# A change to a kernel

A Trainium2 kernel in raw Bass for eight cores. Each change is traced through the code before it is run; then its result is given, and at the end why.

## The reference

~~~python
import jax, jax.numpy as jnp
from jax import lax
import numpy as np
D_MODEL = 1024
BATCH = 8
SEQ = 4096
DEPTH = 4
N_META = 16
N_MIXERS = 3
D_FF = 2816
NORMS_PER_LAYER = 6
RMS_EPS = 1e-6
CONV_WIDTH = 3
GLA_HEADS = 4
GLA_DK = D_MODEL // 2
GLA_DV = D_MODEL
GLA_HK = GLA_DK // GLA_HEADS
GLA_HV = GLA_DV // GLA_HEADS
GLA_RANK = 16
GLA_GATE_NORMALIZER = 16.0
GLA_CHUNK = 64
GLA_IN = 2 * GLA_DK + 2 * GLA_DV + GLA_RANK
SB_HEADS = 16
SB_HEAD_DIM = D_MODEL // SB_HEADS
SB_BLOCK = 128
N_A = (DEPTH + 2) // 3
N_B = (DEPTH + 1) // 3
N_C = DEPTH // 3
kernel_name = 'hybrid_conv_gla_stickbreaking_macaron'
def rmsnorm(x, g):
    xf = x.astype(jnp.float32)
    xf = xf * lax.rsqrt(jnp.mean(xf * xf, axis=-1, keepdims=True) + RMS_EPS)
    return (xf * g.astype(jnp.float32)).astype(x.dtype)
def swiglu(x, w_in, w_out):
    gate, up = jnp.split(x @ w_in, 2, axis=-1)
    return (jax.nn.silu(gate) * up) @ w_out
def short_conv_mixer(x, w_in, conv_w, w_out):
    L = x.shape[1]
    b, c, h = jnp.split(x @ w_in, 3, axis=-1)
    u = c * h
    up = jnp.pad(u, ((0, 0), (CONV_WIDTH - 1, 0), (0, 0)))
    conv = sum(conv_w[tap] * up[:, tap:tap + L] for tap in range(CONV_WIDTH))
    return (b * conv) @ w_out
def gla_mixer(x, w_in, w_gate_up, b_gate, norm_g, w_out):
    Bsz, L, _ = x.shape
    f32 = jnp.float32
    q, k, v, g, a = jnp.split(x @ w_in, [GLA_DK, 2 * GLA_DK, 2 * GLA_DK + GLA_DV, 2 * GLA_DK + 2 * GLA_DV], axis=-1)
    log_a = jax.nn.log_sigmoid((a @ w_gate_up + b_gate).astype(f32)) / GLA_GATE_NORMALIZER
    pad = GLA_CHUNK - N_META
    padf = lambda t: jnp.pad(t.astype(f32), ((0, 0), (pad, 0), (0, 0)))
    q, k, v, log_a = padf(q) * (GLA_HK ** -0.5), padf(k), padf(v), padf(log_a)
    n_chunks = (L + pad) // GLA_CHUNK
    def chunked(t, hd):
        return t.reshape(Bsz, n_chunks, GLA_CHUNK, GLA_HEADS, hd).transpose(1, 0, 3, 2, 4)
    qc, kc, vc = chunked(q, GLA_HK), chunked(k, GLA_HK), chunked(v, GLA_HV)
    bc = jnp.cumsum(chunked(log_a, GLA_HK), axis=3)
    causal = jnp.tril(jnp.ones((GLA_CHUNK, GLA_CHUNK), bool))[:, :, None]
    def step(S, inp):
        qi, ki, vi, bi = inp
        diff = bi[:, :, :, None, :] - bi[:, :, None, :, :]
        decay = jnp.exp(jnp.where(causal, diff, -jnp.inf))
        att = jnp.einsum('bhtd,bhsd,bhtsd->bhts', qi, ki, decay)
        o = jnp.einsum('bhts,bhsv->bhtv', att, vi) + jnp.einsum('bhtd,bhdv->bhtv', qi * jnp.exp(bi), S)
        b_last = bi[:, :, -1:, :]
        S = jnp.exp(b_last[:, :, 0, :, None]) * S + jnp.einsum('bhsd,bhsv->bhdv', ki * jnp.exp(b_last - bi), vi)
        return S, o
    S0 = jnp.zeros((Bsz, GLA_HEADS, GLA_HK, GLA_HV), f32)
    _, o = lax.scan(step, S0, (qc, kc, vc, bc))
    o = o.transpose(1, 0, 3, 2, 4).reshape(Bsz, n_chunks * GLA_CHUNK, GLA_HEADS, GLA_HV)[:, pad:]
    o = rmsnorm(o, norm_g).reshape(Bsz, L, GLA_DV).astype(x.dtype)
    return (o * jax.nn.silu(g)) @ w_out
def stick_breaking_mixer(x, w_in, w_out):
    Bsz, L, _ = x.shape
    f32 = jnp.float32
    q, k, v = jnp.split(x @ w_in, 3, axis=-1)
    heads = lambda t: t.reshape(Bsz, L, SB_HEADS, SB_HEAD_DIM).transpose(0, 2, 1, 3)
    q = heads(q).astype(f32) * (SB_HEAD_DIM ** -0.5)
    k, v = heads(k).astype(f32), heads(v)
    bounds = [(0, N_META)] + [(N_META + i * SB_BLOCK, N_META + (i + 1) * SB_BLOCK)
                              for i in range((L - N_META) // SB_BLOCK)]
    outs = []
    for t0, t1 in bounds:
        z = jnp.einsum('bhtd,bhsd->bhts', q[:, :, t0:t1], k[:, :, :t1])
        strict = jnp.arange(t1)[None, :] < jnp.arange(t0, t1)[:, None]
        log_1m = jnp.where(strict, jax.nn.log_sigmoid(-z), 0.0)
        tail = lax.cumsum(log_1m, axis=3, reverse=True) - log_1m
        w = jnp.where(strict, jnp.exp(jax.nn.log_sigmoid(z) + tail), 0.0)
        outs.append(jnp.einsum('bhts,bhsd->bhtd', w.astype(v.dtype), v[:, :, :t1]))
    o = jnp.concatenate(outs, axis=2).transpose(0, 2, 1, 3).reshape(Bsz, L, D_MODEL)
    return o @ w_out
def setup_inputs(seed: int = 0) -> dict:
    key = jax.random.key(seed)
    ks = jax.random.split(key, 16)
    f32 = jnp.float32
    nrm = lambda kk, shape, fan_in: jax.random.normal(kk, shape, f32) * (fan_in ** -0.5)
    return {
        'x': jax.random.normal(ks[0], (BATCH, SEQ, D_MODEL), f32),
        'meta_tokens': jax.random.normal(ks[1], (N_META, D_MODEL), f32),
        'norm_gains': 1.0 + 0.05 * jax.random.normal(ks[2], (DEPTH, NORMS_PER_LAYER, D_MODEL), f32),
        'ffn_w_in': nrm(ks[3], (DEPTH, 2, D_MODEL, 2 * D_FF), D_MODEL),
        'ffn_w_out': nrm(ks[4], (DEPTH, 2, D_FF, D_MODEL), D_FF),
        'conv_w_in': nrm(ks[5], (N_A, D_MODEL, 3 * D_MODEL), D_MODEL),
        'conv_w': nrm(ks[6], (N_A, CONV_WIDTH, D_MODEL), CONV_WIDTH),
        'conv_w_out': nrm(ks[7], (N_A, D_MODEL, D_MODEL), D_MODEL),
        'gla_w_in': nrm(ks[8], (N_B, D_MODEL, GLA_IN), D_MODEL),
        'gla_w_gate_up': nrm(ks[9], (N_B, GLA_RANK, GLA_DK), GLA_RANK),
        'gla_b_gate': 0.1 * jax.random.normal(ks[10], (N_B, GLA_DK), f32),
        'gla_norm': 1.0 + 0.05 * jax.random.normal(ks[11], (N_B, GLA_HV), f32),
        'gla_w_out': nrm(ks[12], (N_B, GLA_DV, D_MODEL), GLA_DV),
        'sb_w_in': nrm(ks[13], (N_C, D_MODEL, 3 * D_MODEL), D_MODEL),
        'sb_w_out': nrm(ks[14], (N_C, D_MODEL, D_MODEL), D_MODEL),
    }
def reference(x, meta_tokens, norm_gains, ffn_w_in, ffn_w_out, conv_w_in, conv_w, conv_w_out,
              gla_w_in, gla_w_gate_up, gla_b_gate, gla_norm, gla_w_out, sb_w_in, sb_w_out):
    Bsz = x.shape[0]
    meta = jnp.broadcast_to(meta_tokens[None].astype(x.dtype), (Bsz, N_META, D_MODEL))
    h = jnp.concatenate([meta, x], axis=1)
    for i in range(DEPTH):
        g = norm_gains[i]
        h = h + 0.5 * rmsnorm(swiglu(rmsnorm(h, g[0]), ffn_w_in[i, 0], ffn_w_out[i, 0]), g[1])
        kind, j = i % N_MIXERS, i // N_MIXERS
        u = rmsnorm(h, g[2])
        if kind == 0:
            m = short_conv_mixer(u, conv_w_in[j], conv_w[j], conv_w_out[j])
        elif kind == 1:
            m = gla_mixer(u, gla_w_in[j], gla_w_gate_up[j], gla_b_gate[j], gla_norm[j], gla_w_out[j])
        else:
            m = stick_breaking_mixer(u, sb_w_in[j], sb_w_out[j])
        h = h + rmsnorm(m, g[3])
        h = h + 0.5 * rmsnorm(swiglu(rmsnorm(h, g[4]), ffn_w_in[i, 1], ffn_w_out[i, 1]), g[5])
    return h[:, N_META:]
~~~

## The kernel

This version passes the check below. Parts that the changes do not touch are left out, as marked.

~~~python
# ... lines 1 to 3 stand in the diff
import concourse.mybir as mybir
from concourse.bass_utils import run_bass_kernel_spmd
F32 = mybir.dt.float32
BF16 = mybir.dt.bfloat16
ALU = mybir.AluOpType
AF = mybir.ActivationFunctionType
D = 1024
DFF = 2816
NMETA = 16
# ... lines 13 to 21 stand in the diff
        self.rd = []
# ... lines 23 to 28 stand in the diff
class Graph:
    def __init__(self, nc):
        self.nc = nc
        self.ops = []
# ... lines 33 to 38 stand in the diff
        o.eng = eng
        o.calls = calls
        o.seq = len(self.ops)
        o.key = self.pos if self.key is None else self.key
        if self.key is None and eng in ("act", "dve", "pool"):
            o.key -= self.BONUS
        o.dur = dur
        o.lat = lat
        o.nbytes = nbytes
        o.buf = buf
        o.waited = False
        deps = set()
        for b in r:
            deps.update(b.w)
        for b in w:
            if b.w or b.rd:
                b.prev = b.w + b.rd
            deps.update(b.prev)
            b.w = [o]
            b.rd = []
        for b in wp:
            if b.rd:
                b.prev = b.w + b.rd
                b.w = []
                b.rd = []
            deps.update(b.prev)
            b.w.append(o)
        for b in r:
            b.rd.append(o)
        deps.discard(o)
        if after is not None:
            deps.add(after)
        o.deps = deps
        self.ops.append(o)
# ... lines 73 to 90 stand in the diff
    def schedule(self):
        ops = self.ops
# ... lines 93 to 101 left out
        free = {e: 0.0 for e in ENGS}
        dmafree = 0.0
# ... lines 104 to 108 left out
        while len(order) < n:
# ... lines 110 to 121 left out
            while f and f[0][0] <= t:
                _, k, s = heapq.heappop(f)
                heapq.heappush(av[e], (k, s))
            _, s = heapq.heappop(av[e])
# ... lines 126 to 133 stand in the diff
                o.fin = t + o.dur + o.lat
            order.append(o)
# ... lines 136 to 148 left out
    def emit(self):
# ... lines 150 to 153 left out
        for e in ENGS[:4]:
            esem[e] = len(sems)
            sems.append(nc.alloc_semaphore("e_" + e))
        bufsem = {}
        for o in order:
            if o.eng == "sp" and o.buf.sem is None:
                o.buf.sem = len(sems)
                sems.append(nc.alloc_semaphore("d_%s_%d" % (o.buf.name, len(sems))))
# ... lines 162 to 165 left out
        for o in order:
# ... lines 167 to 169 left out
            for d in o.deps:
                if d.eng == "pe" and e == "pe":
                    continue
                s, v = (d.buf.sem, d.val) if d.eng == "sp" else (esem[d.eng], d.val)
# ... lines 174 to 187 left out
            waits.append(out)
# ... lines 189 to 203 left out
        for o, ws in zip(order, waits):
            eng = E[o.eng]
            tg = [(sems[s], d.val if d.eng == "sp" else d.cnt) for s, d in ws]
# ... lines 207 to 214 left out
            if o.eng == "sp":
                ins.then_inc(sems[o.buf.sem], 16)
            elif o.waited:
                ins.then_inc(sems[esem[o.eng]], 1)
        last = {}
        for o in order:
            if o.eng == "sp":
                last[o.buf.sem] = o.val
# ... lines 223 to 227 left out
def build(L, phases=None, plan_only=False):
    NP = L + NMETA
    NT = L // 512
# ... lines 231 to 234 left out
        return nc.dram_tensor(name, list(shape), F32, kind="ExternalInput").ap()
    x_d = din("x", (L, D))
    meta_d = din("meta_tokens", (NMETA, D))
    gains_d = din("norm_gains", (4, 6, D))
# ... lines 239 to 251 left out
    KINDS = []
# ... lines 253 to 257 left out
    def idram(name, shape, dt=BF16):
        return nc.dram_tensor(name, list(shape), dt, kind="Internal").ap()
# ... lines 260 to 263 left out
        T = Tile()
        T.t = t
        T.t0 = 512 * t
        T.n = 512 if t < NT - 1 else 528
        T.blocks = [(i, 128 * i, 128) for i in range(4)]
        T.splits = [(0, 512)]
        T.chains = [(T.t0, 256), (T.t0 + 256, 256)]
# ... lines 271 to 275 left out
    NB = 4 * NT + 1
    NKB = 2 * NT + 1
    h_d = idram("h_scr", [NB, 128, D], F32)
# ... lines 279 to 284 stand in the diff
        if off is None:
            off = cur[0]
# ... lines 287 to 293 stand in the diff
    identf = full(at("identf", (32, 32), F32))
    Ub = full(at("Ub", (128, 128), BF16))
# ... lines 296 to 299 left out
    stt = full(at("stt", (128, 64), F32))
    halo = full(at("halo", (128, 2, 8, 2), F32))
# ... lines 302 to 308 stand in the diff
    hid = full(at("hid", (128, 22, 528), BF16))
# ... lines 310 to 316 stand in the diff
        cur[0] = X0
    region()
# ... lines 319 to 330 stand in the diff
    kg = [full(at("kg%d" % i, (128, 4, 128), BF16)) for i in range(2)]
    kdT = full(at("kdT", (128, 4, 128), BF16))
    kd = [full(at("kd%d" % i, (128, 512), BF16)) for i in range(2)]
    vsb = [full(at("vsb%d" % i, (128, D), BF16)) for i in range(2)]
    sgm = full(at("sgm", (128, D), F32))
    sgt = [full(at("sgt%d" % i, (128, D), F32)) for i in range(2)]
# ... lines 337 to 342 stand in the diff
    tt = [full(at("tt%d" % i, (128, 512), F32)) for i in range(2)]
# ... lines 344 to 352 stand in the diff
    cB = Buf("const")
    gcB = Buf("gcol")
# ... lines 355 to 361 stand in the diff
    hidB = [[Buf("hid%d" % m), Buf("hid%d" % m)] for m in range(22)]
# ... lines 363 to 369 stand in the diff
    stgB = [Buf("stg%d" % i) for i in range(2)]
    hid2B = [[Buf("hid2_%d" % m), Buf("hid2_%d" % m)] for m in range(22)]
    cvoB = [Buf("cvo%d" % i) for i in range(2)]
    convBufs = stgB + cvoB + [x for y in hid2B for x in y]
    wguB, aB, m01B, kdTB, sgmB, ogB = Buf("wgu"), Buf("a"), Buf("m01"), Buf("kdT"), Buf("sgm"), Buf("og")
    SstB = [Buf("Sst") for _ in range(4)]
    SbfB = [[Buf("Sbf") for _ in range(4)] for _ in range(2)]
# ... lines 377 to 385 stand in the diff
        rr[name] = i
        return i % n
    def pe(mms, r, w):
        calls = []
        dur = 0.0
        for kind, a, b, c, st, sp in mms:
            N = int(np.prod(a.shape[1:]))
            if kind == "T":
                calls.append(("transpose", dict(out=a, in_=b, identity=c)))
                dur += 90.0
            else:
                calls.append(("matmul", dict(out=a, lhsT=b, rhs=c, start=st, stop=sp, skip_group_check=True)))
                dur += max(N / 2.4 + 3.0, 90.0)
        return g.op("pe", calls, r=r, w=w, dur=dur, lat=60.0)
    def nfree(ap):
        return int(np.prod(ap.shape[1:]))
    def act(out, in_, func, r, w, wp=(), bias=None, scale=None, accum=None):
        kw = dict(out=out, in_=in_, func=func)
        ex = 0.0
        if bias is not None:
            kw["bias"] = bias
            if not isinstance(bias, float):
                ex = 93.0
        if scale is not None:
            kw["scale"] = scale
        if accum is not None:
            kw["accum_out"] = accum
        if accum is not None:
            ex += 190.0
        return g.op("act", [("activation", kw)], r=r, w=w, wp=wp, dur=nfree(in_) / 1.2 + 60 + ex, lat=130.0)
    def acopy(out, in_, r, w, wp=(), mul=None):
        c = ("copy", dict(out=out, in_=in_)) if mul is None else ("mul", dict(out=out, in_=in_, mul=mul))
        return g.op("act", [c], r=r, w=w, wp=wp, dur=nfree(in_) / 1.2 + 60, lat=180.0)
    def dve(m, r, w, wp=(), n=512, fast=1, extra=0.0, **kw):
        return g.op("dve", [(m, kw)], r=r, w=w, wp=wp, dur=(n / fast + 110) / 0.96 + extra, lat=40.0)
    def pool(m, r, w, wp=(), n=512, rate=2.9, extra=0.0, **kw):
        return g.op("pool", [(m, kw)], r=r, w=w, wp=wp, dur=n * rate + 100 + extra, lat=70.0)
    def dma(out, in_, buf, r=(), w=(), wp=(), after=None):
        nb = int(np.prod(in_.shape)) * mybir.dt.size(in_.dtype)
        nb = max(nb, int(np.prod(out.shape)) * mybir.dt.size(out.dtype))
        return g.op("sp", [("dma_start", dict(out=out, in_=in_))], r=r, w=w, wp=wp, dur=350.0, nbytes=nb, buf=buf, after=after)
    ps = dict(n=8, p=0)
    def bank1():
        i = ps["p"] % ps["n"]
        ps["p"] += 1
        return bank(i), bankB[i]
    def bank2():
        if ps["p"] % 2:
            ps["p"] += 1
        i = ps["p"] % ps["n"]
        ps["p"] += 2
        return pp[i // 2][:, :], [bankB[i], bankB[i + 1]]
# ... lines 438 to 498 left out
    def convert(p, u, engs, dst=None):
# ... lines 500 to 502 left out
        aft = g.lastpe if own else None
# ... lines 504 to 549 left out
    def res_load(dd, db, i):
        if id(db[i]) in rescache:
            s = rescache[id(db[i])]
            return wres[:, s, :], wresB[s]
        s = rot("wres", 24)
# ... lines 555 to 561 stand in the diff
        if p != FIRST:
            return [(h_d[gb, 0:nb, :], 0, nb)], [hB[gb]]
        lo = T.t0 + off
# ... lines 565 to 584 stand in the diff
        k = rot("xn", 2)
        if nb == 128:
            pool("tensor_scalar", [hinB[i], rsB], [xnB[k]], n=1024, rate=1.0, extra=130.0, out=xn[k], in0=hin[i],
                 scalar1=rs, scalar2=1.0, op0=ALU.mult, op1=ALU.mult)
        else:
# ... lines 590 to 617 stand in the diff
            s = grow_ph.index(p)
            rr["grow"] = s
        else:
# ... lines 621 to 638 stand in the diff
                                     in0=hres[i][0:nb, :], in1=tmp[k][0:nb, :], op=ALU.add)
        gb = 4 * T.t + b
        if p != LAST:
            dma(h_d[gb, 0:nb, :], hres[i][0:nb, :], hresB[i], r=[hresB[i]], w=[hB[gb]])
        else:
            lo = T.t0 + off
            a = NMETA if lo == 0 else 0
            dma(out_d[lo + a - NMETA:lo + nb - NMETA, :], hres[i][a:nb, :], hresB[i], r=[hresB[i]], w=[hB[gb]])
    def hb(m, off, n, hB_=None):
        hB_ = hidB if hB_ is None else hB_
        r = []
        if off < 256:
            r.append(hB_[m][0])
        if off + n > 256:
# ... lines 653 to 662 stand in the diff
                mm = []
                for k in range(k0, min(K, k0 + step)):
                    for c in range(2):
                        mm.append(("M", py[0:nb, 512 * c:512 * c + 512], hd[:, k, off:off + nb], wl[k][0][:, 512 * c:512 * c + 512], k == 0, k == K - 1))
                rb = []
                for k in range(k0, min(K, k0 + step)):
                    rb += hb(k, off, nb, hdB) + [wl[k][1]]
# ... lines 670 to 676 stand in the diff
        for q in range(2):
            pe([("M", dst, wap[:, k, 0:m], xs(k), k == 0, k == 7) for k in range(4 * q, 4 * q + 4)], r=[wB] + xB, w=[dB])
    def xB_of(job, c0, n, slot=None):
        bl = (job.T if slot in (None, job.slot) else job.T2).blocks
        return [xnTB[job.slot if slot is None else slot][b] for b, off, nb in bl if off < c0 + n and off + nb > c0]
    def ffn_body(job):
        p, T, s = job.p, job.T, job.slot
        w = weights[p]
        first = p == phases[0] and T.t == 0
        pend = {}
        wl = []
        def get(i):
            if not first:
                return ring_load(w, i)
            if i not in pend:
                a = rot("ring", 8)
                b = rot("ring", 8)
                assert b == a + 1
                u = i // 2
                convert(p, ("in", ffn_in_d[KINDS[p][1], KINDS[p][2]], u), ("dve", "pool", "act"), (ring[:, a:a + 2, :], [ringB[a], ringB[b]]))
                for q, z in ((2 * u, a), (2 * u + 1, b)):
                    pend[q] = (ring[:, z, :].rearrange("p (k n) -> p k n", k=8), ringB[z])
            return pend.pop(i)
        def getres(k):
            if not first:
                return res_load(w.cout, w.coutB, k)
            if ("o", k) not in pend:
                a = rot("wres", 24)
                b = rot("wres", 24)
                assert b == a + 1
                u = [u for u in w.units if u[0] == "row" and u[2] == k // 2][0]
                convert(p, u, ("dve", "pool", "act"), (wres[:, a:a + 2, :], [wresB[a], wresB[b]]))
                rescache[id(w.coutB[k])], rescache[id(w.coutB[k + 1])] = a, b
                pend[("o", k)] = (wres[:, a, :], wresB[a])
                pend[("o", k + 1)] = (wres[:, b, :], wresB[b])
            return pend.pop(("o", k))
        for m in range(22):
# ... lines 714 to 716 left out
            elif not first:
                wu, wuB = get(22 + m)
            else:
# ... lines 720 to 725 stand in the diff
                xs = lambda k: xnT[s][:, k, c0:c0 + n]
# ... lines 727 to 734 left out
                dve("tensor_tensor", [pgB, sgB[i]], [sgB[i]], n=n, out=z, in0=pg[:, 0:n], in1=z, op=ALU.mult)
# ... lines 736 to 742 stand in the diff
        p, T, s = job.p, job.T, job.slot
        w = weights[p]
        ci = 24 + 3 * (KINDS[p][1] // 3)
        hi = KINDS[p][1] // 3
        if T.t == 0:
            pool("memset", [], haloB[hi], n=16, ap=halo[:, hi, :, :], constant=0.0)
        wl = []
# ... lines 750 to 778 left out
        for _ in out_proj(job, 8, wl):
# ... lines 780 to 806 left out
    def gla_body(job):
        p, T, s = job.p, job.T, job.slot
# ... lines 809 to 812 left out
        gr, grB = get_grow(p)
# ... lines 814 to 877 left out
        def mid(b, off, nb):
# ... lines 879 to 893 left out
            pe([("M", pS[:, 256 * h:256 * h + 256], kd[i][0:nb, 128 * h:128 * h + 128], vsb[i][0:nb, 256 * h:256 * h + 256], True, True)
                for h in range(4)], r=[kdB[i], vsbB[i]], w=pSB)
            for h in range(4):
                dve("scalar_tensor_tensor", [SstB[h], eqB[i], pSB[h // 2]], [SstB[h]], n=256, out=Sst[:, h, :], in0=Sst[:, h, :],
# ... lines 898 to 910 stand in the diff
            pt, ptB = bank1()
            ptv = pt.bitcast(BF16).rearrange("p (c t) -> p c t", c=8)
            pe([("T", ptv[:, c, 0:nb], og[0:nb, 128 * c:128 * c + 128], ident[0:nb, 0:nb], 0, 0) for c in range(8)], r=[ogB, cB], w=[ptB])
# ... lines 914 to 921 left out
        bl = T.blocks
# ... lines 923 to 932 left out
    sbx = {}
    def sb_setup():
# ... lines 935 to 947 stand in the diff
        p, T, s = job.p, job.T, job.slot
# ... lines 949 to 976 left out
        for kb, o, npr in kbs_of(T):
            for par in range(2):
# ... lines 979 to 990 left out
                dma(sbx["V"][:, 0:npr, kb, par, :].rearrange("h p f -> p h f"), vv.rearrange("p (h f) -> p h f", h=8), hidB[m][0], r=vB,
                    wp=[sbx["VB"][h][T.t] for h in range(8)])
    def sbo_body(job):
        p, T = job.p, job.T
        w = weights[p]
# ... lines 996 to 1002 stand in the diff
        items = []
        for q0, n in T.chains:
            kmax = (q0 + n - 1) // 256
# ... lines 1006 to 1008 left out
        N = len(items)
# ... lines 1010 to 1013 left out
        AV, AVB = bank(7), bankB[7]
        st = {}
        for i, (q0, n, hp, kb, kmax) in enumerate(items):
            key = k0 + (k1 - k0) * i / N
            while g.pos < key and not sbx.get("flush"):
                yield
            g.key = key
            first, last = kb == kmax, kb == 0
            npr = 128 if kb < 2 * NT else TAIL // 2
# ... lines 1023 to 1032 stand in the diff
                for a, z, wh in ((0, 64, 0), (64, 128, 1)):
                    if kb == 2 * NT:
# ... lines 1035 to 1062 left out
            ti = rot("tt", 2)
            t2 = tt[ti][0:npr, 0:2 * n]
            pool("tensor_tensor", [eeB[ei]], [ttB[ti]], n=2 * n, out=t2.rearrange("p (h n) -> p h n", h=2), in0=e4[:, :, 0, :], in1=e4[:, :, 1, :], op=ALU.add)
# ... lines 1066 to 1088 stand in the diff
    def mmc(n):
        return n / 2.4 + 3
    def job(p, t, part=None):
        jb = Job()
        jb.p, jb.T, jb.part, jb.T2, jb.slot = p, tiles[t], part, None, 0
        kind = KINDS[p][0]
# ... lines 1095 to 1101 stand in the diff
            jb.est, jb.body = 192 * f + 8 * o + tr, conv_body
        elif kind == "gla":
            jb.est, jb.body = 72 * f + 24 * o + tr + len(T.blocks) * 5000, gla_body
# ... lines 1105 to 1108 left out
        jb.pre = part != "O"
        jb.name = (p, t, part)
        return jb
    seq = []
# ... lines 1113 to 1115 left out
        seq = [job(p, t) for p in phases for t in range(NT)]
    else:
        i = phases.index(SB)
        zp = phases[i - 1] if i > 0 else None
        for p in phases[:max(i - 1, 0)]:
            seq += [job(p, t) for t in range(NT)]
        after = phases[i + 1:]
# ... lines 1123 to 1131 left out
        def plan(rho):
            st2 = []
            pos = 0.0
            waited = 0.0
# ... lines 1136 to 1142 stand in the diff
                    if a0[t] is None and bdone[t] is not None and (t == 0 or a1[t - 1] is not None):
                        a0[t] = max(bdone[t], a1[t - 1] if t else 0.0)
                        a1[t] = a0[t] + rho * wts[t]
                cand = []
                hold = NT >= 3 and odone[NT - 1] is None
# ... lines 1148 to 1164 stand in the diff
                    c = min(urgent)
                elif work:
# ... lines 1167 to 1169 left out
                _, _, t, k, _ = c
# ... lines 1171 to 1174 left out
                elif k == "O":
                    jb = job(SB, t, "O")
                    if pos < a1[t]:
                        waited += a1[t] - pos
# ... lines 1179 to 1184 left out
                if k == "Z":
                    zdone[t] = pos
                elif k == "B":
# ... lines 1188 to 1203 stand in the diff
        for jb in st2:
            if jb.part == "O":
                obeg[jb.T.t] = pos
            pos += jb.est
            if jb.part == "B":
                bend[jb.T.t] = pos
        att_win = []
# ... lines 1211 to 1217 stand in the diff
        a_, b_ = seq[i], seq[i + 1]
        if a_ is sbfirst:
# ... lines 1220 to 1238 left out
    pr, prB = hres[0], hresB[0]
# ... lines 1240 to 1243 left out
        pb, pB = bank1()
# ... lines 1245 to 1254 left out
    for i, jb in enumerate(seq):
# ... lines 1256 to 1259 left out
    def need_units(p):
        for q, u in [x for x in bg if x[0] <= p]:
            bg.remove((q, u))
# ... lines 1263 to 1270 stand in the diff
    def run_threads():
        while threads:
# ... lines 1273 to 1281 left out
    g.hook = run_threads
    for i, jb in enumerate(seq):
# ... lines 1284 to 1308 left out
        for _ in jb.body(jb):
# ... lines 1310 to 1312 left out
        if i + 1 < len(seq) and seq[i + 1].pre:
            for _ in pre_gen(seq[i + 1]) if pcur[0] is None else pcur[1]:
                pass
# ... lines 1316 to 1321 stand in the diff
            threads.append((t, attention(jb.T, s, e)))
    g.info = info
    g.schedule()
    g.emit()
    build.graph = g
    return nc
_CACHE = {}
def kernel(**inputs):
    x = np.ascontiguousarray(inputs["x"], dtype=np.float32)
    B, L, _ = x.shape
    key = (L, 12)
    if key not in _CACHE:
# ... lines 1334 to 1343 left out
~~~

## The check

Each version is built for the chip and then run in the instruction-level simulator with its race detector on. The run must end, and the outputs must be finite and agree with the reference within bounds. A version can fail by a data race, a semaphore race, a deadlock, NaN or inf, wrong values, a read of memory that it has not written, or a refusal by the build. The simulator fills memory that was never written with NaN and refuses most reads of bytes that still belong to an earlier tile. The race detector takes semaphore waits and drains, with what follows from them, as order. Queue order serves between TensorE's matmuls and transposes, except in the row-tile case below; on another engine it does not order a compute instruction's write after an earlier compute instruction's read, whatever the distance. It also counts as data races, when nothing orders them, two engines on one PSUM bank and 32-partition quadrant, reads included; two matmuls from different row tiles of one tiling mode into one bank and quadrant; and two Pool instructions in which different Q7 cores both read or both write the same 16 partitions, the cores being counted from each operand's start partition. A wait on an engine's compute instruction covers its earlier compute instructions. Most reads of SBUF or PSUM bytes last written under another tensor's name are refused, padding included.

## Change 1, to the kernel above

~~~diff
--- before.py
+++ after.py
@@ -1,3 +1,4 @@
+import bisect
 import heapq
 import numpy as np
 import concourse.bass as bass
@@ -13,9 +14,13 @@
 EPS = 1e-6
 TAIL = 16
 GLA_ORDER = "TMFO"
+LATE = (5000.0, 6000.0, 9000.0)
+AEND = 16e3
+AHEAD = 25e3
+PL = dict(z=400e3, b=250e3, o=15e3, c=20e3, thru=0, hold=0, rho=0.92)
 ENGS = ("pe", "act", "dve", "pool", "sp")
 class Buf:
-    __slots__ = ("name", "w", "rd", "prev", "sem", "ndma")
+    __slots__ = ("name", "w", "rd", "prev", "sem", "ndma", "lo", "hi")
     def __init__(self, name):
         self.name = name
         self.w = []
@@ -23,6 +28,8 @@
         self.prev = []
         self.sem = None
         self.ndma = 0
+        self.lo = 0
+        self.hi = 1 << 30
 class Op:
     __slots__ = ("eng", "calls", "deps", "key", "seq", "dur", "lat", "nbytes", "buf", "val", "succ", "ndep",
                  "ready", "start", "fin", "idx", "snap", "cnt", "waited")
@@ -33,6 +40,8 @@
         self.pos = 0.0
         self.key = None
         self.lastpe = None
+        self.mainpos = []
+        self.mainpe = []
         self.hook = None
     def op(self, eng, calls, r=(), w=(), wp=(), dur=100.0, lat=60.0, nbytes=0, buf=None, after=None):
         o = Op()
@@ -73,18 +82,23 @@
         if eng == "pe" and self.key is None:
             self.pos += dur
             self.lastpe = o
+            self.mainpos.append(self.pos)
+            self.mainpe.append(o)
             if self.hook is not None:
                 self.hook()
         return o
+    def ago(self, d):
+        i = bisect.bisect_left(self.mainpos, self.pos - d)
+        return self.mainpe[i] if i < len(self.mainpe) and self.pos > d else None
     def alias(self, new, old):
-        prev = []
-        for b in old:
-            prev += b.w + b.rd if (b.w or b.rd) else b.prev
-        prev = list(dict.fromkeys(prev))
         for b in new:
+            prev = []
+            for a in old:
+                if a.lo < b.hi and b.lo < a.hi:
+                    prev += a.w + a.rd if (a.w or a.rd) else a.prev
             b.w = []
             b.rd = []
-            b.prev = prev
+            b.prev = list(dict.fromkeys(prev))
     XLAT = {"pe": 150.0, "act": 80.0, "dve": 80.0, "pool": 80.0, "sp": 60.0}
     SLACK = 0.0
     BONUS = 0.0
@@ -126,8 +140,8 @@
             o = ops[s]
             o.start = t
             if e == "sp":
-                free[e] = t + 350.0
-                dmafree = max(dmafree, t + 350.0) + o.nbytes / 300.0
+                free[e] = t + o.dur
+                dmafree = max(dmafree, t + o.dur) + o.nbytes / 300.0
                 o.fin = dmafree + 1900.0
             else:
                 free[e] = t + o.dur
@@ -279,6 +293,7 @@
     hB = [Buf("h%d" % i) for i in range(NB)]
     base = (nc.sbuf_base + 63) // 64 * 64
     cur = [base]
+    span = {}
     def at(name, shape, dt, off=None):
         f = int(np.prod(shape[1:])) * mybir.dt.size(dt)
         f = (f + 31) // 32 * 32
@@ -287,7 +302,12 @@
             cur[0] += f
             assert cur[0] <= nc.sbuf_usable_end, (name, cur[0])
         t = nc.alloc_sbuf_tensor_at(name, list(shape), dt, offset=off)
+        span[name] = (off, off + f)
         return t
+    def bind(bufs, *names):
+        for b in bufs:
+            b.lo = min(span[n][0] for n in names)
+            b.hi = max(span[n][1] for n in names)
     def full(t):
         return t[tuple(slice(None) for _ in t.shape)]
     ident = full(at("ident", (128, 128), BF16))
@@ -302,7 +322,7 @@
     grow = [full(at("grow%d" % i, (128, D), F32)) for i in range(2)]
     ring = full(at("ring", (128, 8, 1024), BF16))
     wres = full(at("wres", (128, 24, 1024), BF16))
-    hin = [full(at("hin%d" % i, (128, D), F32)) for i in range(2)]
+    hin_ = [full(at("hin%d" % i, (128, D), F32)) for i in range(2)]
     hres = [full(at("hres%d" % i, (128, D), F32)) for i in range(2)]
     xn = [full(at("xn%d" % i, (128, D), BF16)) for i in range(2)]
     xnT = [full(at("xnT%d" % i, (128, 8, 528), BF16)) for i in range(2)]
@@ -310,7 +330,7 @@
     sg = [full(at("sg%d" % i, (128, 528), F32)) for i in range(4)]
     ux = [full(at("ux%d" % i, (128, 530), F32)) for i in range(2)]
     tmp = [full(at("tmp%d" % i, (128, D), F32)) for i in range(2)]
-    junk = [full(at("junk%d" % i, (128, D), BF16)) for i in range(2)]
+    junk = [full(at("junk", (128, D), BF16))]
     X0 = cur[0]
     XEND = nc.sbuf_usable_end
     def region():
@@ -319,12 +339,10 @@
     stg = [full(at("stg%d" % i, (128, 2048), F32)) for i in range(2)]
     hid2 = full(at("hid2", (128, 22, 528), BF16))
     cvo = [full(at("cvo%d" % i, (128, 2, 1024), BF16)) for i in range(2)]
+    conv_end = cur[0]
     region()
-    wgu = full(at("wgu", (32, 512), BF16))
-    a_aug = full(at("a_aug", (32, 528), BF16))
     Sst = full(at("Sst", (128, 4, 256), F32))
     Sbf = [full(at("Sbf%d" % i, (128, 4, 256), BF16)) for i in range(2)]
-    m01 = full(at("m01", (128, 4, 128), BF16))
     Lg = [full(at("Lg%d" % i, (128, 512), BF16)) for i in range(2)]
     eq = [full(at("eq%d" % i, (128, 4, 128), F32)) for i in range(2)]
     qg = [full(at("qg%d" % i, (128, 4, 128), BF16)) for i in range(2)]
@@ -337,6 +355,10 @@
     attT = [full(at("attT%d" % i, (128, 512), BF16)) for i in range(2)]
     og = full(at("og", (128, D), BF16))
     ogT = [full(at("ogT%d" % i, (128, 8, 128), BF16)) for i in range(2)]
+    cur[0] = max(cur[0], conv_end)
+    wgu = full(at("wgu", (32, 512), BF16))
+    a_aug = full(at("a_aug", (32, 528), BF16))
+    m01 = full(at("m01", (128, 4, 128), BF16))
     region()
     NE = 3
     ee = [full(at("ee%d" % i, (128, 1024), F32)) for i in range(NE)]
@@ -344,9 +366,10 @@
     La = [full(at("La%d" % i, (128, 512), BF16)) for i in range(2)]
     Ga = [full(at("Ga%d" % i, (128, 512), F32)) for i in range(2)]
     wa = [full(at("wa%d" % i, (128, 1024), BF16)) for i in range(2)]
-    kv = [full(at("kv%d" % i, (128, 3, 4, 256), BF16)) for i in range(3)]
+    NKV = 5
+    kv = [full(at("kv%d" % i, (128, 3, 2, 256), BF16)) for i in range(NKV)]
     qa = [full(at("qa%d" % i, (128, 256), BF16)) for i in range(2)]
-    oa = [full(at("oa%d" % i, (128, 256), BF16)) for i in range(2)]
+    oT = full(at("oT", (128, 8, 528), BF16))
     pp = [nc.alloc_psum_tensor("pp%d" % i, [128, 1024], F32) for i in range(4)]
     def bank(i):
         return pp[i // 2][:, (i % 2) * 512:(i % 2) * 512 + 512]
@@ -355,7 +378,7 @@
     growB = [Buf("grow") for _ in range(2)]
     ringB = [Buf("ring%d" % i) for i in range(8)]
     wresB = [Buf("wres%d" % i) for i in range(24)]
-    hinB = [Buf("hin") for _ in range(2)]
+    hin_B = [Buf("hin") for _ in range(2)]
     hresB = [Buf("hres") for _ in range(2)]
     xnB = [Buf("xn") for _ in range(2)]
     xnTB = [[Buf("xnT") for _ in range(5)] for _ in range(2)]
@@ -363,7 +386,7 @@
     sgB = [Buf("sg") for _ in range(4)]
     uxB = [Buf("ux") for _ in range(2)]
     tmpB = [Buf("tmp") for _ in range(2)]
-    junkB = [Buf("junk") for _ in range(2)]
+    junkB = [Buf("junk")]
     haloB = [[Buf("halo") for _ in range(8)] for _ in range(2)]
     sttB = [Buf("st") for _ in range(64)]
     bankB = [Buf("bank%d" % i) for i in range(8)]
@@ -377,9 +400,25 @@
     LgB, eqB, qgB, kgB, kdB, vsbB, sgtB, attTB, ogTB = [[Buf("gl") for _ in range(2)] for _ in range(9)]
     glaBufs = [wguB, aB, m01B, kdTB, sgmB, ogB] + SstB + SbfB[0] + SbfB[1] + LgB + eqB + qgB + kgB + kdB + vsbB + sgtB + attTB + ogTB
     eeB = [Buf("ee") for _ in range(NE)]
-    ttB, LaB, GaB, waB, qaB, oaB = [[Buf("at") for _ in range(2)] for _ in range(6)]
-    kvB = [Buf("kv") for _ in range(3)]
-    attBufs = eeB + ttB + LaB + GaB + waB + qaB + oaB + kvB
+    ttB, LaB, GaB, waB, qaB = [[Buf("at") for _ in range(2)] for _ in range(5)]
+    oTB = [Buf("oT") for _ in range(8)]
+    kvB = [Buf("kv") for _ in range(NKV)]
+    for i in range(2):
+        bind([stgB[i]], "stg%d" % i)
+        bind([cvoB[i]], "cvo%d" % i)
+        for nm, bs in (("Lg", LgB), ("eq", eqB), ("qg", qgB), ("kg", kgB), ("kd", kdB), ("vsb", vsbB), ("sgt", sgtB), ("attT", attTB), ("ogT", ogTB),
+                       ("tt", ttB), ("La", LaB), ("Ga", GaB), ("wa", waB), ("qa", qaB)):
+            bind([bs[i]], nm + str(i))
+        bind(SbfB[i], "Sbf%d" % i)
+    bind([x for y in hid2B for x in y], "hid2")
+    for nm, bs in (("wgu", [wguB]), ("a_aug", [aB]), ("m01", [m01B]), ("kdT", [kdTB]), ("sgm", [sgmB]), ("og", [ogB]), ("Sst", SstB)):
+        bind(bs, nm)
+    for i in range(NE):
+        bind([eeB[i]], "ee%d" % i)
+    for i in range(NKV):
+        bind([kvB[i]], "kv%d" % i)
+    bind(oTB, "oT")
+    attBufs = eeB + ttB + LaB + GaB + waB + qaB + oTB + kvB
     rr = {}
     def rot(name, n):
         i = rr.get(name, -1) + 1
@@ -555,7 +594,7 @@
         for k in [k for k, v in rescache.items() if v == s]:
             del rescache[k]
         rescache[id(db[i])] = s
-        dma(wres[:, s, :], dd[i], wresB[s], r=[db[i]], w=[wresB[s]])
+        dma(wres[:, s, :], dd[i], wresB[s], r=[db[i]], w=[wresB[s]], after=g.ago(AHEAD))
         return wres[:, s, :], wresB[s]
     def h_src(p, T, b, off, nb):
         gb = 4 * T.t + b
@@ -565,20 +604,24 @@
         if lo == 0:
             return [(meta_d[:, :], 0, NMETA), (x_d[0:nb - NMETA, :], NMETA, nb)], []
         return [(x_d[lo - NMETA:lo - NMETA + nb, :], 0, nb)], []
-    def h_load(p, T, b, off, nb, dst, dB):
+    def h_load(p, T, b, off, nb, dst, dB, after=None):
         ps_, rb = h_src(p, T, b, off, nb)
         for src, a, z in ps_:
-            dma(dst[a:z, :], src, dB, r=rb, wp=[dB])
+            dma(dst[a:z, :], src, dB, r=rb, wp=[dB], after=after)
     def rstd_of(ss, ssB, nb, c, eps_col):
         l1, l1B = col()
         act(l1[0:nb], ss[0:nb], AF.Ln, [ssB, cB], [l1B], scale=c, bias=cst[0:nb, eps_col:eps_col + 1])
         l2, l2B = col()
         act(l2[0:nb], l1[0:nb], AF.Exp, [l1B], [l2B], scale=-0.5)
         return l2, l2B
-    def pre_stats(p, T, b, off, nb):
+    def pre_stats(p, T, b, off, nb, spare=False):
         i = rot("hin", 2)
+        if spare and rot("spare", 4) > 1:
+            hin, hinB = tmp, tmpB
+        else:
+            hin, hinB = hin_, hin_B
         h_load(p, T, b, off, nb, hin[i], hinB[i])
-        j = rot("junk", 2)
+        j = rot("junk", 1)
         ss, ssB = col()
         act(junk[j][0:nb, :], hin[i][0:nb, :], AF.Square, [hinB[i]], [junkB[j], ssB], accum=ss[0:nb])
         rs, rsB = rstd_of(ss, ssB, nb, 1.0 / D, 0)
@@ -590,28 +633,29 @@
             dve("tensor_scalar", [hinB[i], rsB], [xnB[k]], n=1024, out=xn[k][0:nb, :], in0=hin[i][0:nb, :],
                 scalar1=rs[0:nb], scalar2=None, op0=ALU.mult)
         return k
-    def pre_T(slot, b, off, nb, k):
-        pb, pB = (bank(5), bankB[5]) if ps["n"] == 4 else bank1()
-        pv = pb.bitcast(BF16).rearrange("p (c t) -> p c t", c=8)
-        hook, g.hook = g.hook, None
-        pe([("T", pv[:, c, 0:nb], xn[k][0:nb, 128 * c:128 * c + 128], ident[0:nb, 0:nb], 0, 0) for c in range(8)],
-           r=[xnB[k], cB], w=[pB])
-        o = xnT[slot][:, :, off:off + nb]
-        if b % 2:
-            acopy(o, pv[:, :, 0:nb], [pB], [xnTB[slot][b]])
-        else:
-            dve("tensor_copy", [pB], [xnTB[slot][b]], n=8 * nb, out=o, in_=pv[:, :, 0:nb])
-        g.hook = hook
+    def pre_T(slot, b, off, nb, k, on_pe=False):
+        if on_pe:
+            pb, pB = bank1()
+            pv = pb.bitcast(BF16).rearrange("p (c t) -> p c t", c=8)
+            pe([("T", pv[:, c, 0:nb], xn[k][0:nb, 128 * c:128 * c + 128], ident[0:nb, 0:nb], 0, 0) for c in range(8)], r=[xnB[k], cB], w=[pB])
+            o = xnT[slot][:, :, off:off + nb]
+            if b % 2:
+                acopy(o, pv[:, :, 0:nb], [pB], [xnTB[slot][b]])
+            else:
+                dve("tensor_copy", [pB], [xnTB[slot][b]], n=8 * nb, out=o, in_=pv[:, :, 0:nb])
+            return
+        g.op("sp", [("dma_start_transpose", dict(out=xnT[slot][:, :, off:off + nb], in_=xn[k][0:nb, :]))], r=[xnB[k]], w=[xnTB[slot][b]],
+             dur=2000.0, nbytes=4096 * nb, buf=xnTB[slot][b])
     def pre_gen(job):
         p, T, slot = job.p, job.T, job.slot
         bl = [(T, slot) + x for x in T.blocks]
         if job.T2 is not None:
             bl += [(job.T2, 1 - slot) + x for x in job.T2.blocks]
         for i in range(0, len(bl), 2):
-            ks = [pre_stats(p, T, b, off, nb) for T, _, b, off, nb in bl[i:i + 2]]
+            ks = [pre_stats(p, T, b, off, nb, job is seq[0]) for T, _, b, off, nb in bl[i:i + 2]]
             yield
             for (_, sl, b, off, nb), k in zip(bl[i:i + 2], ks):
-                pre_T(sl, b, off, nb, k)
+                pre_T(sl, b, off, nb, k, job is seq[0])
     grow_ph = [None, None]
     def get_grow(p):
         if p in grow_ph:
@@ -621,18 +665,17 @@
             s = rot("grow", 2)
             grow_ph[s] = p
             n = weights[p].post
-            dma(grow[s], gains_d[n // 6, n % 6:n % 6 + 1, :].partition_broadcast(128), growB[s], w=[growB[s]])
+            dma(grow[s], gains_d[n // 6, n % 6:n % 6 + 1, :].partition_broadcast(128), growB[s], w=[growB[s]], after=g.lastpe)
         return grow[s], growB[s]
-    def post(p, T, b, off, nb, py, pyB, gr, grB):
+    def post(p, T, b, off, nb, py, pyB, gr, grB, after=None):
         w = weights[p]
         hf = w.half
         i = rot("hres", 2)
-        h_load(p, T, b, off, nb, hres[i], hresB[i])
-        j = rot("junk", 2)
+        h_load(p, T, b, off, nb, hres[i], hresB[i], after)
+        k = rot("tmp", 2)
         ss, ssB = col()
-        act(junk[j][0:nb, :], py[0:nb, :], AF.Square, pyB, [junkB[j], ssB], accum=ss[0:nb])
+        act(tmp[k].bitcast(BF16)[0:nb, 0:D], py[0:nb, :], AF.Square, pyB, [tmpB[k], ssB], accum=ss[0:nb])
         rs, rsB = rstd_of(ss, ssB, nb, (4.0 if hf else 1.0) / D, 1 if hf else 0)
-        k = rot("tmp", 2)
         dve("scalar_tensor_tensor", pyB + [rsB, grB], [tmpB[k]], n=1024, out=tmp[k][0:nb, :], in0=py[0:nb, :], scalar=rs[0:nb],
             in1=gr[0:nb, :], op0=ALU.mult, op1=ALU.mult)
         (pool if nb == 128 else dve)("tensor_tensor", [tmpB[k], hresB[i]], [hresB[i]], n=1024, **({"rate": 2.4} if nb == 128 else {}), out=hres[i][0:nb, :],
@@ -653,10 +696,24 @@
             r.append(hB_[m][1])
         return r
     def parts_of(job):
+        if job.part == "O":
+            return [(job.T, 0, oT, [[x, x] for x in oTB])]
         return [(job.T, job.slot, hid, hidB)] + ([(job.T2, 1 - job.slot, hid2, hid2B)] if job.T2 is not None else [])
     def out_proj(job, K, wl, hooks=True):
         gr, grB = get_grow(job.p)
-        for T, hd, hdB, b, off, nb in [(T, hd, hdB) + bl for T, _, hd, hdB in parts_of(job) for bl in T.blocks]:
+        bl = [(T, hd, hdB) + bl for T, _, hd, hdB in parts_of(job) for bl in T.blocks]
+        if job is seq[0] and K == 22 and ps["n"] == 8:
+            quad, bl = bl[:4], bl[4:]
+            aft = g.lastpe
+            py4 = [bank2() for _ in quad]
+            for k in range(K):
+                for (T, hd, hdB, b, off, nb), (py, pyB) in zip(quad, py4):
+                    pe([("M", py[0:nb, 512 * c:512 * c + 512], hd[:, k, off:off + nb], wl[k][0][:, 512 * c:512 * c + 512], k == 0, k == K - 1) for c in range(2)],
+                       r=hb(k, off, nb, hdB) + [wl[k][1]], w=pyB)
+            for (T, hd, hdB, b, off, nb), (py, pyB) in zip(quad, py4):
+                post(job.p, T, b, off, nb, py, pyB, gr, grB, aft)
+        for T, hd, hdB, b, off, nb in bl:
+            aft = g.lastpe if job is seq[0] else None
             py, pyB = bank2()
             step = 2
             for k0 in range(0, K, step):
@@ -670,7 +727,7 @@
                 pe(mm, r=rb, w=pyB)
                 if k0 == (K // 3) // 2 * 2 and (b > 0 or K < 22):
                     yield
-            post(job.p, T, b, off, nb, py, pyB, gr, grB)
+            post(job.p, T, b, off, nb, py, pyB, gr, grB, aft)
             if K == 22:
                 bg_run()
     def mm8(dst, dB, wap, wB, xs, xB, m=128):
@@ -720,6 +777,8 @@
                 wu, wuB = pend.pop(22 + m)
             if not first:
                 wl.append(getres(m))
+            elif m % 4 == 3:
+                wl += [getres(len(wl)), getres(len(wl) + 1)]
             for T, s, hd, hdB, c0, n in [q[:4] + sp for q in parts_of(job) for sp in q[0].splits]:
                 pg, pgB = bank1()
                 pu, puB = bank1()
@@ -736,7 +795,7 @@
                 dve("tensor_tensor", [puB, sgB[i]], hb(m, c0, n, hdB), n=n, out=hd[:, m, c0:c0 + n], in0=pu[:, 0:n], in1=z, op=ALU.mult)
             bg_run()
         if first:
-            wl = [getres(k) for k in range(22)]
+            wl += [getres(k) for k in range(len(wl), 22)]
         yield
         yield from out_proj(job, 22, wl)
     def conv_body(job):
@@ -898,13 +957,12 @@
                     scalar=eq[i][:, h, nb - 1:nb], in1=pS[:, 256 * h:256 * h + 256], op0=ALU.mult, op1=ALU.add)
             pool("tensor_copy", SstB, SbfB[1 - i], n=1024, rate=1.0, out=Sbf[1 - i], in_=Sst)
             q4 = [col() for _ in range(4)]
-            j = rot("junk", 2)
             for h in range(4):
-                act(junk[j][0:nb, 256 * h:256 * h + 256], po[0:nb, 256 * h:256 * h + 256], AF.Square, [poB[h // 2]], [q4[h][1]], [junkB[j]], accum=q4[h][0][0:nb])
+                act(og[0:nb, 256 * h:256 * h + 256], po[0:nb, 256 * h:256 * h + 256], AF.Square, [poB[h // 2]], [q4[h][1]], [ogB], accum=q4[h][0][0:nb])
             rs = [rstd_of(q4[h][0], q4[h][1], nb, 1.0 / 256, 0) for h in range(4)]
             for h in range(4):
                 cs = slice(256 * h, 256 * h + 256)
-                dve("scalar_tensor_tensor", [poB[h // 2], rs[h][1], sgtB[i]], [], [ogB], n=256, out=og[0:nb, cs], in0=po[0:nb, cs],
+                dve("scalar_tensor_tensor", [poB[h // 2], rs[h][1], sgtB[i]] + ([ogB] if h == 0 else []), [], [ogB], n=256, out=og[0:nb, cs], in0=po[0:nb, cs],
                     scalar=rs[h][0][0:nb], in1=sgt[i][0:nb, cs], op0=ALU.mult, op1=ALU.mult)
         def back_t(b, off, nb):
             i = blk[b]
@@ -935,13 +993,12 @@
         sbx["K"] = idram("sb_k", [8, 128, NKB, 256])
         sbx["V"] = idram("sb_v", [8, 128, NKB, 2, 128])
         sbx["Q"] = idram("sb_q", [8, 128, NP])
-        sbx["O"] = idram("sb_o", [8, 128, NP])
-        for nm in "KQOV":
+        for nm in "KQV":
             sbx[nm + "B"] = [[Buf("sb" + nm) for _ in range(NT)] for _ in range(8)]
         g.alias(attBufs, convBufs)
-        for i in range(3):
-            dve("memset", [], [], [kvB[i]], n=1024, ap=kv[i][64:128, 0, :, :], constant=0.0)
-            dve("memset", [], [], [kvB[i]], n=1024, ap=kv[i][0:64, 1, :, :], constant=0.0)
+        for i in range(NKV):
+            dve("memset", [], [], [kvB[i]], n=512, ap=kv[i][64:128, 0, :, :], constant=0.0)
+            dve("memset", [], [], [kvB[i]], n=512, ap=kv[i][0:64, 1, :, :], constant=0.0)
     def kbs_of(T):
         return [(2 * T.t + i, 256 * i, 128) for i in range(2)] + ([(2 * NT, 512, TAIL // 2)] if T.n > 512 else [])
     def sbq_body(job):
@@ -996,7 +1053,6 @@
         wl = []
         for c in range(8):
             wl.append(res_load(w.cout, w.coutB, c))
-            dma(hid[:, c, 0:T.n], sbx["O"][c, :, T.t0:T.t0 + T.n], hidB[c][0], r=[sbx["OB"][c][T.t]], w=hidB[c])
         yield
         yield from out_proj(job, 8, wl)
     def attention(T, k0, k1):
@@ -1023,10 +1079,10 @@
             if first:
                 qi = rot("qa", 2)
                 dma(qa[qi][:, 0:n], sbx["Q"][hp, :, q0:q0 + n], qaB[qi], r=[sbx["QB"][hp][T.t]], w=[qaB[qi]])
-            if first or kb % 4 == 3:
-                b0 = kb // 4 * 4
+            if first or kb % 2 == 1:
+                b0 = kb // 2 * 2
                 nk = kb - b0 + 1
-                vi = rot("kv", 3)
+                vi = rot("kv", NKV)
                 ts = sorted(set(min(k // 2, NT - 1) for k in range(b0, kb + 1)))
                 kr = [sbx["KB"][hp][t] for t in ts]
                 vr = [sbx["VB"][hp][t] for t in ts]
@@ -1066,23 +1122,32 @@
             li = rot("La", 2)
             l2 = La[li][0:npr, 0:2 * n]
             act(l2, t2, AF.Ln, [ttB[ti]], [LaB[li]], bias=1.0)
+            g.key = key + LATE[0]
             pe([("M", S[:, 0:2 * n], Ub[0:npr, :], l2, first, True)], r=[LaB[li], cB], w=[SB])
+            g.key = key
             gi = rot("Ga", 2)
             g2 = Ga[gi][0:npr, 0:2 * n]
             act(g2, S[0:npr, 0:2 * n], AF.Exp, [SB], [GaB[gi]], scale=-1.0)
             if not last:
+                g.key = key + LATE[1]
                 pe([("M", S[:, 0:2 * n], Vb[0:npr, :], l2, False, True)], r=[LaB[li], cB], w=[SB])
+                g.key = key
             wi = rot("wa", 2)
             w4 = wa[wi][0:npr, 0:4 * n].rearrange("p (a h n) -> p a h n", a=2, h=2)
             gb_ = g2.rearrange("p (h n) -> p h n", h=2).unsqueeze(1).broadcast_to([npr, 2, 2, n])
             dve("tensor_tensor", [eeB[ei], GaB[gi]], [waB[wi]], n=4 * n, extra=270.0, out=w4, in0=e4.rearrange("p h a n -> p a h n"), in1=gb_, op=ALU.mult)
+            g.key = key + LATE[2]
             pe([("M", AV[:, 0:2 * n], K[0:npr, 2, kl, 128 * par:128 * par + 128], wa[wi][0:npr, 2 * n * par:2 * n * par + 2 * n],
                  first and par == 0, last and par == 1) for par in range(2)], r=[kvB[vi], waB[wi]], w=[AVB])
+            g.key = key
             if last:
-                oi = rot("oa", 2)
-                dve("tensor_copy", [AVB], [], [oaB[oi]], n=n, out=oa[oi][0:64, 0:n], in_=AV[0:64, 0:n])
-                dve("tensor_copy", [AVB], [], [oaB[oi]], n=n, out=oa[oi][64:128, 0:n], in_=AV[64:128, n:2 * n])
-                dma(sbx["O"][hp, :, q0:q0 + n], oa[oi][:, 0:n], oaB[oi], r=[oaB[oi]], wp=[sbx["OB"][hp][T.t]])
+                g.key = None
+                while T.t > 0 and not sbx.get(("o", T.t - 1)):
+                    yield
+                g.key = key
+                o = q0 - T.t0
+                dve("tensor_copy", [AVB], [], [oTB[hp]], n=n, out=oT[0:64, hp, o:o + n], in_=AV[0:64, 0:n])
+                dve("tensor_copy", [AVB], [], [oTB[hp]], n=n, out=oT[64:128, hp, o:o + n], in_=AV[64:128, n:2 * n])
             g.key = None
     class Job:
         pass
@@ -1095,7 +1160,7 @@
         T = tiles[t]
         f = sum(mmc(n) for _, n in T.splits)
         o = len(T.blocks) * 2 * mmc(512)
-        tr = len(T.blocks) * 720.0
+        tr = 0.0
         if kind == "ffn":
             jb.est, jb.body = 352 * f + 22 * o + tr, ffn_body
         elif kind == "conv":
@@ -1136,7 +1201,7 @@
             zdone, bdone, odone = [None] * NT, [None] * NT, [None] * NT
             prog = [0] * NT
             a0, a1 = [None] * NT, [None] * NT
-            lastn = None
+            lastn = []
             total = NT * (1 + (zp is not None) + 1 + len(after))
             while len(st2) < total:
                 for t in range(NT):
@@ -1148,17 +1213,17 @@
                 for t in range(NT):
                     need = 0.0 if t == 0 else 1e12 if a1[t - 1] is None else a1[t - 1]
                     if zp is not None and zdone[t] is None and all(zdone[u] is not None for u in range(t)):
-                        cand.append((need - 400e3, 2, t, "Z", None))
+                        cand.append((need - PL['z'], 2, t, "Z", None))
                     if bdone[t] is None and (zp is None or zdone[t] is not None) and all(bdone[u] is not None for u in range(t)):
-                        cand.append((need - 250e3, 1, t, "B", (zp, t, None)))
+                        cand.append((need - PL['b'], 1, t, "B", (zp, t, None)))
                     if odone[t] is None and a1[t] is not None and all(odone[u] is not None for u in range(t)):
-                        cand.append((a1[t] + 15e3, 0, t, "O", None))
+                        cand.append((a1[t] + PL['o'], 0, t, "O", None))
                     if odone[t] is not None and prog[t] < len(after) and (
                             t == 0 or KINDS[after[prog[t]]][0] != "conv" or prog[t - 1] > prog[t]):
                         pr = (SB, t, "O") if prog[t] == 0 else (after[prog[t] - 1], t, None)
-                        if not (hold and t == NT - 2 and prog[t] > 0):
-                            cand.append((a1[t] + 20e3, 3, t, "C", pr))
-                ok = [c for c in cand if c[4] != lastn or c[4] is None]
+                        if not (hold and t == NT - 2 and prog[t] >= PL['hold']):
+                            cand.append((a1[t] + PL['c'], 3, t, "C", pr))
+                ok = [c for c in cand if c[4] not in lastn or c[4] is None]
                 urgent = [c for c in ok if c[3] in "ZBO" and c[0] <= pos]
                 work = [c for c in ok if c[3] == "C"]
                 if urgent:
@@ -1188,16 +1253,19 @@
                     bdone[t] = pos
                 elif k == "O":
                     odone[t] = pos
-                lastn = jb.name
+                lastn = [jb.name] + (lastn if k == "O" and PL["thru"] else [])
                 st2.append(jb)
             return waited, st2
         rho = max(lin - tail - head, 0.3 * lin) / sum(wts)
-        for _ in range(60):
+        if PL['rho']:
+            rho *= PL['rho']
+        for _ in range(1 if PL['rho'] else 60):
             waited, st2 = plan(rho)
             if waited < 20e3:
                 break
             rho *= 0.99
         sbfirst = st2[0]
+        build.rho = rho
         seq += st2
         pos = 0.0
         bend, obeg = [0.0] * NT, [0.0] * NT
@@ -1211,7 +1279,7 @@
         e = 0.0
         for t in range(NT):
             s_ = max(bend[t], e)
-            e = max(obeg[t] - 20e3, s_ + 10e3)
+            e = max(obeg[t] - AEND, s_ + 10e3)
             att_win.append((s_, e))
     i = 0
     while NT > 2 and i + 1 < len(seq) and (sbfirst is None or seq[i + 1] is not sbfirst):
@@ -1263,8 +1331,10 @@
             convert(q, u, (("pool",), ("dve",))[rot("bge", 2)])
     bgpos[0] = seq[0].est * 0.7
     bgpos[1] = (s1len - bgpos[0]) / (len(bg) + 6) if bg else 1e9
-    for _ in pre_gen(seq[0]):
-        pass
+    for i, _ in enumerate(pre_gen(seq[0])):
+        if i == 1:
+            g.key = g.pos + 1.0
+    g.key = None
     info = []
     threads = []
     pcur = [None, None]
@@ -1316,6 +1386,8 @@
             pcur = [None, None]
         if glap is not None and jb.p == glap and jb.T.t == NT - 1:
             bgpos[0] = g.pos
+        if jb.part == "O":
+            sbx[("o", jb.T.t)] = True
         if jb.part == "B":
             t = jb.T.t
             s, e = (x + sbx["pos0"] for x in att_win[t])
~~~

### Trace

1. The diff, in order:
   - Imports `bisect`; adds tuning constants; `Buf` gains `lo`/`hi`.
   - `Graph` gains `mainpos`/`mainpe` and `ago`; `alias` keeps only byte-overlapping predecessors; the SP duration becomes `o.dur`.
   - `span`/`bind` record byte ranges.
   - `hin` is renamed `hin_`; `junk` falls from 2 slots to 1; `wgu`, `a_aug`, `m01` move past `conv_end`; `kv` goes from 3 slots of 4 blocks to 5 slots of 2; `oa` is replaced by `oT` (8 x 528 bf16).
   - `res_load`, `get_grow`, `h_load` take an `after` edge.
   - `pre_stats` may borrow `tmp`; `pre_T` becomes a DMA transpose, except in `seq[0]`.
   - `post` squares into `tmp`; the first job's `out_proj` uses eight banks; `getres` is interleaved in that job.
   - GLA squares go into `og`.
   - The DRAM O scratch goes; attention writes `oT`, with `LATE` keys and a wait on the previous O job.
   - Planner constants and `hold`/`lastn` change.

2. `ago` and `after`. `bisect_left(self.mainpos, self.pos - d)` picks an already created PE op, or None. `deps.add(after)` therefore points backward in `ops`, and no cycle can form. SP waits on that op's semaphore; the value comes from the general emit path. Closed.

3. Space. In bytes from X0:
   - conv: 16384 + 23232 + 8192 = 47808.
   - GLA up to `ogT`: 46080. The cursor is raised to 47808, then 1024 + 1056 + 1024 gives 50912.
   - attention: 12288 + 4096 + 2048 + 4096 + 4096 = 26624; kv 5 x 3072 gives 41984; qa gives 43008; oT 8448 gives 51456.

   The former maximum was GLA, 46080 + 3104 = 49184, so the region grows by 2272. `junk` returns 2048, for a net of +224. The printed fixed tensors come to about 157312 + 1024; with 51456 that is 209792. The limit is near 212992 (208 KiB, as the Trainium skill's SBUF page puts the usable size), leaving 3200 for lines 296 to 299 and the base. A (128,128) bf16 `Vb` and about 30 gain columns come to roughly 1.2 KiB. It probably fits, though not provably, as those lines are left out.

4. Do overlap-only aliases lose an ordering? Conv covers [0, 47808) without gaps, so GLA-to-conv-to-attention carries every predecessor below that. `oT` spans 43008 to 51456 and overlaps `wgu`, `a_aug`, `m01` at 47808 to 50912, which no conv buffer touches. `g.alias(attBufs, convBufs)` gives `oT` no direct edge to them. Is that a WAR race?

5. Following it: `oT` is first written by `dve("tensor_copy", [AVB], [], [oTB[hp]], ...)`, which waits on the AV matmul. GLA is an earlier phase than the one feeding SB, and `seq` runs `phases[:max(i - 1, 0)]` over all tiles first. Main PE ops take `g.pos` as key, which is only heap priority; attention's buffers below 47808 carry GLA's predecessors through conv, so GLA's matmuls precede attention's on PE. A PE wait covers earlier PE instructions, so PE reads of `wgu` and `a_aug` are ordered. The `m01` reader is in left-out lines; a mask product feeding a matmul is ordered too, since that matmul waited on it. This closes through the AV wait, not through `oT`'s own alias.

6. DMA transpose. `out=xnT[slot][:, :, off:off + nb], in_=xn[k][0:nb, :]`: bf16, SBUF destination, nb 128 or 16. The Trainium skill's DMA page asks for HWDGE, 2-byte elements, partitions a multiple of 16 and 32-byte alignment. Row stride 528 x 2 = 1056 = 33 x 32, and the tail offset 512 x 2 = 1024. All hold. That page also warns that two transposing streams corrupt each other; every transpose here is on SP, one stream. The 3-D output is [128, 8, nb] for input [nb, 1024], the layout that the old path produced; whether the builder takes it is not shown.

7. Its semaphore: `buf=xnTB[slot][b]`, +16 each. A second transpose into one block depends on the PE readers, which waited for the first, so counts 16 and 32 cannot be confused. The pool's rewrite of `xn[k]` depends on the DMA as a reader of `xnB[k]`. Ten such semaphores and two for `tmp` are small beside the 256 on the core, of which some are reserved. Closed.

8. `spare` in `seq[0]`: blocks 0 and 1 give `rot("spare", 4)` of 0, 1 and use `hin_`; blocks 2 and 3 give 2, 3 and use `tmp[0]`, `tmp[1]`. Later `post` writes `tmp` with `w=[tmpB[k], ssB]`, depending on the readers of the loaded rows. The Square's bf16 junk fills `tmp`'s low half, and the DVE product overwrites it with `w=[tmpB[k]]`, after the ACT op. Ordered.

9. `og` in GLA. The four ACT squares go in by `wp=[ogB]`. DVE h=0 also reads `ogB`, so it takes all four as deps and joins `ogB.rd`. At h=1 `b.rd` is non-empty: `prev` becomes the acts plus o0, and `w` becomes [o1]. h=2 and h=3 append, with `prev` as deps. The transpose depends on o1, o2, o3 but not o0; o1 waited on o0, so o0 is covered. ACT and DVE reads of `po` are also separated. Closed.

10. First `out_proj`: four `bank2()` calls take all eight banks, one accumulation group per 512-column bank, `k == 0` to `k == 21`. `py` is read by ACT, then by DVE after `rs`, so no two engines read it together. `wl` gets pairs at m = 3, 7, 11, 15, 19 (10 entries), then 10 to 21. `[getres(len(wl)), getres(len(wl) + 1)]` is evaluated before the extension, so indices are right and `b == a + 1` holds.

11. `kv`: for kb=16 (NT=8) b0=16, nk=1; kb=15: b0=14, nk=2; kb=14 no load; kb=1: b0=0, nk=2. Two blocks per slot suffice. Memsets zero both off-halves of all five. `kl` is set in left-out lines; only `kb - b0` would fit.

12. `oT` reuse. Attention of T holds its copy until `sbx[("o", T.t - 1)]`, set after the O body of T-1, so the copy sees that projection's PE reads in `oTB.rd`. Could it spin for ever? O jobs are planned in order, so when O(T) needs its attention, flag T-1 is set. The flush lines are left out; a per-tile drain terminates. The tile's chains write every column on both partition halves before O reads them.

13. `LATE` keys move only heap priority; S and AV accumulation order is kept by `SB` and `AVB` deps. `hold` 0 blocks only tile NT-2's C jobs, while Z, B, O of NT-1 stay available. `g.key` in `seq[0]`'s pre is reset to None.

14. Weighing: no certain fault appears. The riskiest new access is the `oT` write over `wgu`/`a_aug`/`m01`, closed by the AV matmul wait in PE order. Remaining risk is a build refusal (the 3-D transpose output, 224 more bytes) or the unseen flush. The forecast is a pass.

Verdict before the run: it passes the check (chance of passing: 75 in 100).

### Result

The version passed the check. It also gave the right result on a Trainium2 chip.

## Why change 1 passed

A near version gave wrong values:

~~~text
output 0 (8, 4096, 1024): relative error 1.296e-01 (under 2e-2 is asked for); farthest at (7, 114, 246): -0.08319252729415894 for -5.172778606414795
~~~

From that version to this one:

~~~diff
--- before.py
+++ after.py
@@ -1142,4 +1142,8 @@
             g.key = key
             if last:
+                g.key = None
+                while T.t > 0 and not sbx.get(("o", T.t - 1)):
+                    yield
+                g.key = key
                 o = q0 - T.t0
                 dve("tensor_copy", [AVB], [], [oTB[hp]], n=n, out=oT[0:64, hp, o:o + n], in_=AV[0:64, 0:n])
@@ -1383,4 +1387,6 @@
         if glap is not None and jb.p == glap and jb.T.t == NT - 1:
             bgpos[0] = g.pos
+        if jb.part == "O":
+            sbx[("o", jb.T.t)] = True
         if jb.part == "B":
             t = jb.T.t
~~~

The easiest place to break was the move of the attention output from DRAM scratch into one SBUF tensor. The old `sbx["O"]` kept every tile's columns apart by `T.t0`; `oT` holds one tile, since `o = q0 - T.t0` starts at 0 for each. `Graph.op` takes dependencies only from operations already created, so the copy for tile T must be created after the projection of T-1, or that projection has no reads in `oTB` to order against and later reads T's columns as its own.

The loop `while T.t > 0 and not sbx.get(("o", T.t - 1)): yield`, with `sbx[("o", jb.T.t)] = True` set once the operations of the O body have been created, enforces this. Program creation order is the rule, and it comes from the code.

The near version differs only in lacking these lines. Its output is finite and wrong, farthest at (7, 114, 246), a row of tile 0. That likely means tile 1's early chain overwrote columns of tile 0 before its O job was created; the message names no pair. Every edge recorded was honoured, so a wrong value resulted, not a race.

The run that passed shows no fault in the `oT` bytes over `wgu`, `a_aug` and `m01`.

The trace in hindsight. The forecast was right. Step 12 decided it, naming the flag, the reads in `oTB.rd` and the wait; step 14 ranked the alias overlap as riskier, but the near version's run shows that the flag was the critical line.

Step 3's sum "12288 + 4096 + 2048 + 4096 + 4096 = 26624" holds on a recount: `ee` takes 12288, `tt`, two (128, 512) F32 tiles, 4096, `La` 2048, `Ga` 4096 and `wa` 4096.

Steps 3, 5, 11 and 12 rested partly on left-out lines: the remaining constants, the `m01` reader, `kl` and the flush. The pass settles the space doubt, the 3-D transpose output, and that the wait ends.

To carry over. When a per-tile DRAM scratch becomes one SBUF buffer reused by every tile, and dependencies come from creation order, check that the next tile's write is created only after the last tile's reader.
